# A change to a kernel

A Trainium2 kernel in raw Bass. Each change is traced through the code before it is run; then its result is given, and at the end why.

## The inputs

From the reference program:

~~~python
D_MODEL = 2048
BATCH = 1
SEQ = 256
DEPTH = 1
EPS = 1e-6
CHUNK = 128
A_GROUPS = 8
A_WIDTH = 1024
A_GROUP_DIM = A_WIDTH // A_GROUPS
B_WIDTH = 1024
SHORT_CONV = 3
ATTN_HEADS = 8
ATTN_HEAD_DIM = 128
C_WIDTH = ATTN_HEADS * ATTN_HEAD_DIM
IDX_HEADS = 16
IDX_HEAD_DIM = 64
TOPK_MAX = 256
Q_BLOCK = 128
NUM_BUCKETS = 32
MAX_DISTANCE = 128
NEG_INF = -1e30
SECTION_SIZES = (
    A_WIDTH, A_WIDTH, A_WIDTH,
    B_WIDTH, B_WIDTH, B_WIDTH, B_WIDTH,
    C_WIDTH, C_WIDTH, C_WIDTH, C_WIDTH,
    IDX_HEADS * IDX_HEAD_DIM, IDX_HEAD_DIM, IDX_HEADS,
    D_MODEL, D_MODEL, D_MODEL,
)
IN_COLS = 18512
kernel_name = "hybrid_gated_sgu_shortconv_dsa"
_drawn_inputs = setup_inputs
def setup_inputs(seed: int = 0) -> dict:
    key = jax.random.key(seed)
    ks = jax.random.split(key, 14)
    f32 = jnp.float32
    nrm = lambda k, shape, s: jax.random.normal(k, shape, f32) * s
    return {
        "x": nrm(ks[0], (BATCH, SEQ, D_MODEL), 1.0),
        "norm_g": 1.0 + nrm(ks[1], (DEPTH, D_MODEL), 0.02),
        "w_in": nrm(ks[2], (DEPTH, D_MODEL, IN_COLS), D_MODEL ** -0.5),
        "a_ws": nrm(ks[3], (DEPTH, A_GROUPS, CHUNK, CHUNK), CHUNK ** -0.5),
        "a_b": 1.0 + nrm(ks[4], (DEPTH, A_GROUPS, CHUNK), 0.1),
        "b_conv": nrm(ks[5], (DEPTH, SHORT_CONV, B_WIDTH), SHORT_CONV ** -0.5),
        "p_a": nrm(ks[6], (DEPTH, A_WIDTH, D_MODEL), A_WIDTH ** -0.5),
        "p_b": nrm(ks[7], (DEPTH, B_WIDTH, D_MODEL), B_WIDTH ** -0.5),
        "p_c": nrm(ks[8], (DEPTH, C_WIDTH, D_MODEL), C_WIDTH ** -0.5),
        "w_o": nrm(ks[9], (DEPTH, D_MODEL, D_MODEL), D_MODEL ** -0.5),
        "rel_bias": nrm(ks[10], (NUM_BUCKETS, ATTN_HEADS), 0.5),
        "final_g": 1.0 + nrm(ks[11], (D_MODEL,), 0.02),
    }
def setup_inputs(seed=0):
    import zlib
    import numpy as np
    out = dict(_drawn_inputs(seed))
    spreads = {}
    factors = {'norm_g': 3.01, 'final_g': 8.444, 'a_b': 5.079, 'rel_bias': 4.338}
    for name, (base, spread) in spreads.items():
        noise = np.random.default_rng([zlib.crc32(name.encode()), seed]).standard_normal(out[name].shape)
        drawn = base * np.exp(spread * noise) if base else spread * noise
        out[name] = __import__('jax').numpy.asarray(drawn.astype(out[name].dtype))
    for name, factor in factors.items():
        out[name] = (out[name] * factor).astype(out[name].dtype)
    return out
~~~

## The kernel

This version passes the check below. Parts that the changes do not touch are left out, as marked.

~~~python
from contextlib import ExitStack
import concourse.bass as bass
from concourse import mybir
F32 = mybir.dt.float32
F32R = mybir.dt.float32r
ACT = mybir.ActivationFunctionType
ALU = mybir.AluOpType
AX_X = mybir.AxisListType.X
P = 128
SEQ = 256
D = 2048
T = SEQ // P
KD = D // P
WIDTH = 1024
KW = WIDTH // P
HEADS = 8
IDX_HEADS = 16
IDX_DIM = 64
TOPK = 64
BUCKETS = 32
MAX_DISTANCE = 128
TAPS = 3
SKEW = 3 * P
EPS = 1e-6
NEG = -1e30
TAKEN = -3e38
SCALE = float(P) ** -0.5
WARM_UP = 14
PIECES = [(0, 256), (256, 512), (512, 1024), (1024, 1536), (1536, 2048)]
N = 512
RING = 4
KS = 2
SUB = KD // KS
SUBP = KW // KS
A_U, A_V, A_Z = 0, 1024, 2048
B_G, B_C, B_X, B_Z = 3072, 4096, 5120, 6144
C_Q, C_K, C_V, C_Z = 7168, 8192, 9216, 10240
I_Q, I_K = 11264, 12288
G_A, G_B, G_C = 12368, 14416, 16464
IKW = IDX_DIM + IDX_HEADS
# ... lines 41 to 55 left out
SUBO = SUBP0 + 4 * 3 * SUBP
CH1, CH2, CH3, CH4, CH5, CH6, CH7, CHP, CHO = 0, 4, 12, 14, 18, 26, 34, 36, 48
Q, K, V, BG, BX, BZ = 0, 2, 4, 6, 8, 10
EARLY = 12
CZ, IQ, BC, AZ, YB, AU, AV, GB, GC, GA = 0, 2, 2, 2, 2, 4, 6, 6, 10, 14
KEEP = 18
def trunk(nc, x, norm_g, w_in, a_ws, a_b, b_conv, p_a, p_b, p_c, w_o, rel_bias, final_g,
          flip, buckets, out):
    table_dram = nc.dram_tensor("bias_table", (HEADS, SKEW), F32).ap()
    rows = lambda w: w.rearrange("(k p) n -> p k n", p=P)
    w_in_v, w_o_v = rows(w_in[0]), rows(w_o[0])
    p_v = [rows(p_c[0]), rows(p_a[0]), rows(p_b[0])]
    x_v = x[0].rearrange("(t p) d -> p t d", p=P)
    out_v = out[0].rearrange("(t p) d -> p t d", p=P)
    with ExitStack() as ctx:
        def sb(name, shape, dt=F32):
            return ctx.enter_context(nc.sbuf_tensor(name, shape, dt))
        def sem(name):
            return ctx.enter_context(nc.semaphore(name))
        raw = sb("raw", [P, RING, KS * N])
        wh = sb("wh", [P, RING, KS * N], F32R)
        wl = sb("wl", [P, RING, KS * N], F32R)
        hh = sb("hh", [P, KD, SEQ], F32R)
        hl = sb("hl", [P, KD, SEQ], F32R)
        guard = nc.sbuf_tensor("early", [P, T, EARLY * N], F32)
# ... lines 81 to 86 left out
        ident = sb("ident", [P, P])
# ... lines 88 to 93 left out
        psum = ctx.enter_context(nc.psum_tensor("psum", [P, 8, N], F32))
        acc = [psum[:, t] for t in range(T)]
        bank = [psum[:, 2 + i] for i in range(6)]
        acc_p = [[psum[:, T * b + t] for t in range(T)] for b in range(3)]
        bank_m = [psum[:, 6 + i] for i in range(2)]
        def section(buf, slot, n=2):
            return buf[:, :, slot * N:(slot + n) * N]
        def chunk(buf, slot, t):
            return buf[:, t, bass.ds(slot * N, N)]
        def block(buf, slot, i):
            return buf[:, :, bass.ds(slot * N + i * P, P)]
        def blk(ap):
            return ap.rearrange("p (a c) -> p a c", c=P)
        x_s = section(keep, 4, 4)
        squared = section(keep, 0, 4)
        g_s = early[0:KD, 1, N:N + P]
        g_t = early[:, 1, 2 * N:2 * N + KD]
        one = early[:, 1, 3 * N:3 * N + 1]
        one_root = early[:, 1, 3 * N + 1:3 * N + 2]
        ikw_acc = psum[0:IKW, 2, 0:SEQ]
        row_acc = psum[0:IDX_DIM, 2, SEQ:]
        x_t = [psum[:, 2 + k // 2 % 6, k % 2 * SEQ:(k % 2 + 1) * SEQ] for k in range(KD)]
        diag = early[:, 1, 4 * N:4 * N + SEQ]
        ones = early[:, 1, 5 * N:5 * N + IDX_DIM]
        inv_row = early[0:IDX_DIM, 1, 6 * N:6 * N + SEQ]
        ws_s = early[:, 0, 0:KW * P]
        small = early[:, 0, 2048:2048 + P]
        onehot = early[0:BUCKETS, 0, 2560:2560 + SKEW]
        rel = early[0:BUCKETS, 0, 3072:3072 + HEADS]
        table = early[0:HEADS, 0, 3584:3584 + SKEW]
        iw_n = early[:, 0, 4096:4096 + T * IDX_HEADS]
# ... lines 125 to 147 left out
        ssq = stats[:, 22:32].rearrange("p (t c) -> p t c", t=T)
        var, root, inv, tmp2 = stats[:, 32:34], stats[:, 34:36], stats[:, 36:38], stats[:, 38:40]
        rest, warm = stats[:, 40:42], stats[:, 42:43]
        x_loaded = [sem(f"x_loaded{i}") for i in range(len(PIECES))]
        g_loaded = sem("g_loaded")
        ident_ready, small_loaded = sem("ident_ready"), sem("small_loaded")
        raw_loaded = [sem(f"raw_loaded{s}") for s in range(RING)]
        high_split = sem("high_split")
        low_split = sem("low_split")
        sub_used = sem("sub_used")
        tile0_done = sem("tile0_done")
        evac = [sem(f"evac{t}") for t in range(T)]
        sq_done, var_done, root_done = sem("sq_done"), sem("var_done"), sem("root_done")
        norm_step = sem("norm_step")
        const_ready, gt_done, gt_ready = sem("const_ready"), sem("gt_done"), sem("gt_ready")
        diag_ready, row_done, ik_ready = sem("diag_ready"), sem("row_done"), sem("ik_ready")
        xt_done, hh_ready, hl_ready = sem("xt_done"), sem("hh_ready"), sem("hl_ready")
        iws_ready, iwt_done, iw_ready = sem("iws_ready"), sem("iwt_done"), sem("iw_ready")
        small_done, small_ready, ws_masked = sem("small_done"), sem("small_ready"), sem("ws_masked")
# ... lines 167 to 189 left out
        def _(sp):
            def load_x(i):
                c = slice(*PIECES[i])
                sp.dma_start(x_s[:, :, c], x_v[:, :, c]).then_inc(x_loaded[i], 16)
            def load_first(g):
                sp.dma_start(raw[:, g].rearrange("p (k c) -> p k c", k=KS),
                             w_in_v[:, KS * g:KS * g + KS, C_Z:C_Z + N]).then_inc(raw_loaded[g], 16)
            def load(n, slot, k0, weights, col):
                sp.wait_ge(low_split, n - RING + 1)
                sp.dma_start(raw[:, slot].rearrange("p (k c) -> p k c", k=KS),
                             weights[:, k0:k0 + KS, bass.ds(col, N)]).then_inc(raw_loaded[slot], 16)
            load_first(0)
            load_x(0)
            load_x(1)
            load_first(1)
            load_x(2)
            load_first(2)
            load_first(3)
            load_x(3)
            load_x(4)
            for g in range(RING, SUB):
                load(g, g % RING, KS * g, w_in_v, C_Z)
            for n in range(2):
                sp.wait_ge(low_split, SUB + n - RING + 1)
                sp.dma_start(raw[:, n, 0:KW * IKW].rearrange("p (k c) -> p k c", k=KW),
                             w_in_v[:, n * KW:(n + 1) * KW, I_K:I_K + IKW]).then_inc(raw_loaded[n], 16)
            for g in range(SUB):
                load(SUB1 + SUB + g, (SUB1 + g) % RING, KS * g, w_in_v, C_Z + N)
            first = SUB1 + 2 * SUB
# ... lines 219 to 223 left out
            with sp.Fori(0, 4) as j:
                for b in range(3):
                    for g in range(SUBP):
                        n = SUBP * b + g
                        load(SUBP0 + 3 * SUBP * j + n, (SUB1 + n) % RING, KS * g, p_v[b], N * j)
            sp.wait_ge(yt_done, 8)
            sp.wait_ge(yl_ready, 12)
            sp.dma_start(x_o, x_v).then_inc(xo_loaded, 16)
            with sp.Fori(0, 4) as j:
                for g in range(SUB):
                    load(SUBO + SUB * j + g, (SUB1 + g) % RING, KS * g, w_o_v, N * j)
            sp.wait_ge(merge_ready, 4 * T)
            sp.dma_start(fg_all, final_g.unsqueeze(0).to_broadcast([P, D])).then_inc(fg_loaded, 16)
            for i in range(2):
                half = slice(i * WIDTH, (i + 1) * WIDTH)
                sp.wait_ge(y_ready[i], 2)
                sp.dma_start(out_v[:, 0, half], y_out[:, 0, half]).then_inc(stored, 16)
            for i, c in enumerate((slice(3 * N, 4 * N), slice(0, N))):
                sp.wait_ge(y_ready[0], 3 + i)
                sp.dma_start(out_v[:, 1, c], y_out[:, 1, c]).then_inc(stored, 16)
            sp.wait_ge(stored, 16 * 4)
            sp.wait_ge(y_stored, 16)
        @block_.gpsimd
        def _(pool):
            pool.memset(ident[:], 0.0).then_inc(ident_ready, 1)
            pool.wait_ge(ident_ready, 1)
            pool.affine_select(out=ident[:], in_=ident[:], compare_op=ALU.not_equal, fill=1.0, base=0,
                               pattern=[[-1, P]], channel_multiplier=1).then_inc(ident_ready, 1)
            pool.wait_ge(x_loaded[2], 16)
            pool.dma_start(rel, rel_bias).then_inc(small_loaded, 16)
            pool.dma_start(small[0:KW], a_b[0]).then_inc(small_loaded, 16)
            pool.dma_start(small[KW:KW + TAPS * KW], b_conv[0].rearrange("r (k c) -> (r k) c", c=P)).then_inc(small_loaded, 16)
            pool.dma_start(onehot, buckets).then_inc(small_loaded, 16)
            pool.dma_start(flip_s[:], flip).then_inc(small_loaded, 16)
            pool.dma_start(ws_s.rearrange("p (g s) -> p g s", g=KW), a_ws[0].rearrange("g t s -> t g s")).then_inc(small_loaded, 16)
            pool.wait_ge(table_ready, 1)
            pool.dma_start(table_dram, table).then_inc(table_stored, 16)
            pool.wait_ge(table_stored, 16)
            pool.dma_start(bias, bass.AP(table_dram.tensor, 0, [[1, P], [SKEW, HEADS], [1, SEQ]])).then_inc(bias_loaded, 16)
            pool.wait_ge(small_ready, 4)
            pool.affine_select(out=ws_t[:], in_=ws_t[:], compare_op=ALU.is_ge, fill=0.0, base=0,
                               pattern=[[0, KW], [1, P]], channel_multiplier=-1).then_inc(ws_masked, 1)
            pool.wait_ge(score_step, 1 + 4 * HEADS)
            for i, c in enumerate((0, SEQ)):
                pool.affine_select(out=score[:, c:c + P], in_=score[:, c:c + P], compare_op=ALU.is_ge, fill=NEG,
                                   base=P - 1, pattern=[[-1, P]], channel_multiplier=-1).then_inc(score_masked, 1)
            pool.wait_ge(mask_ready, 1)
            for c in (0, SEQ):
                pool.affine_select(out=mask[:, c:c + P], in_=mask[:, c:c + P], compare_op=ALU.is_ge, fill=NEG,
                                   base=P - 1, pattern=[[-1, P]], channel_multiplier=-1).then_inc(bias_masked, 1)
            pool.wait_ge(bias_masked, 2)
            pool.wait_ge(bias_loaded, 16)
            for h in range(HEADS):
                pool.tensor_tensor(bias_m[:, h, 0:P], bias[:, h, P:SEQ], mask[:, 0:P], ALU.add).then_inc(bias_masked, 1)
                pool.tensor_tensor(bias_m[:, h, P:], bias[:, h], mask[:, P:], ALU.add).then_inc(bias_masked, 1)
            pool.wait_ge(fg_loaded, 16)
            for j in range(4):
                for t in range(T if j < 3 else 1):
                    c = slice(j * N, (j + 1) * N)
                    pool.wait_ge(xo_ready[t], j + 1)
                    pool.tensor_tensor(y_out[:, t, c], x_o[:, t, c], fg_all[:, c], ALU.mult).then_inc(xf_ready, 1)
        @block_.scalar
        def _(act):
            def split(n, slot, turn, width=KS * N):
                act.wait_ge(raw_loaded[slot], 16 * (turn + 1))
                act.copy(wh[:, slot, 0:width], raw[:, slot, 0:width]).then_inc(high_split, 1)
            def split_ahead(base, it, per, g):
                act.wait_ge(sub_used, base + per * it + g + 1)
                split(0, (SUB1 + g) % RING, (base - SUB1) // RING + (per // RING) * it + (SUB1 + g) // RING + 1)
            def move(q, dst):
                act.wait_ge(tile0_done, q + 1)
                act.activation(dst, acc[0], ACT.Copy, scale=inv[:, 0:1]).then_inc(evac[0], 1)
            act.dma_start(g_s, norm_g.rearrange("o (k c) -> (o k) c", c=P)).then_inc(g_loaded, 16)
            act.wait_ge(const_ready, 1)
            act.activation(one_root, one, ACT.Sqrt)
            def square(t, i):
                half = slice(i * WIDTH, (i + 1) * WIDTH)
                act.activation(squared[:, t, half], x_s[:, t, half], ACT.Square, scale=D ** -0.5,
                               accum_out=ssq[:, t, i:i + 1]).then_inc(sq_done, 1)
            act.wait_ge(gt_done, 1)
            act.copy(g_t, bank[5][:, 0:KD]).then_inc(gt_ready, 1)
            split(0, 0, 0)
            act.wait_ge(gt_ready, 1)
            for j in range(SUB):
                act.wait_ge(xt_done, j + 1)
                for k in range(KS * j, KS * j + KS):
                    act.activation(hh[:, k], x_t[k], ACT.Copy, scale=g_t[:, k:k + 1]).then_inc(hh_ready, 1)
                if j in (3, 4):
                    act.wait_ge(x_loaded[j - 1], 16)
                    square(j - 3, 0)
                if j in (5, 6):
                    act.wait_ge(x_loaded[4], 16)
                    square(j - 5, 1)
                if j < SUB - 1:
                    if j + 1 >= RING:
                        act.wait_ge(sub_used, j + 2 - RING)
                    split(j + 1, (j + 1) % RING, (j + 1) // RING)
            act.wait_ge(var_done, 1)
            act.activation(root, var, ACT.Sqrt).then_inc(root_done, 1)
            for n in range(2):
                act.wait_ge(sub_used, SUB + n - RING + 1)
                split(SUB + n, n, 2, KW * IKW)
            act.wait_ge(sub_used, SUB - 1)
            split(SUB1 + SUB, 2, 2)
            act.wait_ge(inv_ready, 1)
            move(CH1, chunk(keep, CZ, 0))
            act.wait_ge(sub_used, SUB)
            split(SUB1 + SUB + 1, 3, 2)
            act.wait_ge(sub_used, SUB + 1)
            split(SUB1 + SUB + 2, 0, 3)
            act.wait_ge(sub_used, SUB + 2)
            act.mul(iw_s, ikw_acc[IDX_DIM:IKW], IDX_HEADS ** -0.5 * IDX_DIM ** -0.5).then_inc(iws_ready, 1)
            split(SUB1 + SUB + 3, 1, 3)
            act.wait_ge(small_done, 3)
            act.copy(ab_t[:], bank[1][:, 0:KW]).then_inc(small_ready, 1)
            act.copy(conv_t[:], bank[1][:, KW:KW + TAPS * KW].rearrange("p (r k) -> p r k", r=TAPS)).then_inc(small_ready, 1)
            for i in range(2):
                act.copy(ws_t[:, 4 * i:4 * i + 4], blk(bank[2 + i])).then_inc(small_ready, 1)
            act.wait_ge(table_done, 1)
            act.copy(table, bank[4][0:HEADS, 0:SKEW]).then_inc(table_ready, 1)
            act.wait_ge(iwt_done, 1)
            for t in range(T):
                act.activation(iw_n[:, t * IDX_HEADS:(t + 1) * IDX_HEADS], bank[5][:, t * IDX_HEADS:(t + 1) * IDX_HEADS],
                               ACT.Copy, scale=inv[:, t:t + 1]).then_inc(iwn_ready, 1)
            with act.Fori(1, 4) as c:
                for g in range(SUB):
# ... lines 350 to 352 left out
            act.wait_ge(iwf_done, 1)
            act.copy(iw[:], bank[5][:, 0:T * IDX_HEADS].rearrange("p (t h) -> p t h", t=T)).then_inc(iw_ready, 1)
            act.wait_ge(table_stored, 16)
            def relus(i):
                act.wait_ge(index_done, i + 1)
                act.wait_ge(score_step, 4 * i + 1)
                for h in range(2):
                    act.activation(relu[:, h], bank[1 + h][:, 0:384], ACT.Relu).then_inc(relu_ready, 1)
# ... lines 361 to 393 left out
            def heads_in(v):
                for w, slot in enumerate((Q, K)):
                    act.copy(qk_s[:, w], block(early, slot, v)).then_inc(qk_ready, 1)
            def heads_turned(v):
                act.wait_ge(qkt_done, v + 1)
                act.copy(qk_t, bank[0]).then_inc(qkt_ready, 1)
            def exponents(v):
                act.wait_ge(soft_step, 4 * v + 4)
                if first_visit(v) >= 1:
                    act.wait_ge(probt_done, v)
                for i, part_ in enumerate((slice(0, P), slice(P, 384))):
                    act.activation(prob[:, part_], logit[:, part_], ACT.Exp, bias=nmax[:, i:i + 1],
                                   accum_out=rowsum[:, i:i + 1]).then_inc(prob_ready, 1)
            def attention_chunk(c):
                for g in range(SUB):
                    if g == 0:
                        heads_in(c)
                    if g == 2:
                        heads_turned(c)
                    if g == 4 and first_visit(c) >= 1:
                        exponents(c - 1)
                    if g == SUB - 1:
                        move(CH5 + c, chunk(keep, AZ + c, 0))
                    split_ahead(SUB5, c, SUB, g)
# ... lines 418 to 424 left out
            def mixing_chunk(c):
                for g in range(SUB):
                    if g == 0:
                        for w, slot in enumerate((BX, BG)):
                            act.copy(cg_s[:, w], block(early, slot, c)).then_inc(cg_ready, 1)
                        act.copy(wsg, ws_t[:, bass.ds(c, 1)].rearrange("p a t -> p (a t)")).then_inc(wsg_ready, 1)
                    if g == 4 and first_visit(c) == 0:
                        exponents(7)
                    if g == SUB - 1:
                        move(CH6 + c, chunk(keep, GC + c, 0))
                    split_ahead(SUB6, c, SUB, g)
# ... lines 436 to 458 left out
            def high_merged(j, i):
                act.wait_ge(mt_done, 2 * j + i + 1)
                act.copy(hh[:, bass.ds(4 * j + 2 * i, 2)], bank_m[i].rearrange("p (k t) -> p k t", k=2)).then_inc(mh_ready, 1)
            def outputs(j, first):
                for n in range(3 * SUBP):
                    if n % SUBP == 0:
                        gate = (GC, GA, GB)[n // SUBP]
                        here = keep[:, :, bass.ds((gate + j) * N, N)]
                        act.activation(here, here, ACT.Sigmoid).then_inc(sig_ready, 1)
                    if n in (2, 3) and not first:
                        high_merged(j - 1, n - 2)
                    split_ahead(SUBP0, j, 3 * SUBP, n)
# ... lines 471 to 473 left out
            def squares(j, t):
                act.wait_ge(xo_ready[t], j + 1)
                act.activation(part[:, t], x_o[:, t, bass.ds(j * N, N)], ACT.Square, scale=D ** -0.5,
                               accum_out=ssq[:, t, bass.ds(j, 1)]).then_inc(ssq_ready, 1)
# ... lines 478 to 487 left out
            for g in range(SUB - RING):
# ... lines 489 to 491 left out
                split_ahead(SUBO, 3, SUB, g)
            def root_of_row(t, last):
                act.activation(root[:, t:t + 1], ssq[:, t, last:last + 1], ACT.Sqrt, bias=rest[:, t:t + 1]).then_inc(root_done, 1)
            act.activation(warm, inv[:, 0:1], ACT.Sqrt)
            squares(3, 0)
# ... lines 497 to 501 left out
            for i in (2, 3):
                here = y_out[:, 0, i * N:(i + 1) * N]
                act.activation(here, here, ACT.Copy, scale=inv[:, 0:1]).then_inc(y_ready[1], 1)
            act.wait_ge(rest_ready, 2)
            act.wait_ge(last_ready, 1)
            root_of_row(1, 4)
            act.wait_ge(inv_ready, 3)
            for i in (1, 2):
                here = y_out[:, 1, i * N:(i + 1) * N]
                act.activation(here, here, ACT.Copy, scale=inv[:, 1:2]).then_inc(y_ready[1], 1)
            act.wait_ge(y_ready[1], 4)
            act.dma_start(out_v[:, 1, N:3 * N], y_out[:, 1, N:3 * N]).then_inc(y_stored, 16)
        @block_.vector
        def _(dve):
            def split(n, slot, width=KS * N):
                dve.wait_ge(high_split, n + 1)
                dve.tensor_tensor(wl[:, slot, 0:width], raw[:, slot, 0:width], wh[:, slot, 0:width].bitcast(F32),
                                  ALU.subtract).then_inc(low_split, 1)
            def split_ahead(base, it, per, g):
                split(base + per * it + g + RING, (SUB1 + g) % RING)
            def move(q, last, dst):
                dve.wait_ge(sub_used, last + 1)
                dve.tensor_scalar(dst, acc[1], inv[:, 1:2], None, ALU.mult).then_inc(evac[1], 1)
            steps = [0]
            dve.memset(one, 1.0).then_inc(const_ready, 1)
            dve.memset(ones, 1.0).then_inc(diag_ready, 1)
            split(0, 0)
            dve.wait_ge(ident_ready, 2)
            dve.wait_ge(gt_ready, 1)
            for j in range(SUB):
                dve.wait_ge(hh_ready, KS * j + KS)
                for k in range(KS * j, KS * j + KS):
                    dve.scalar_tensor_tensor(hl[:, k], x_t[k], g_t[:, k:k + 1], hh[:, k].bitcast(F32),
                                             ALU.mult, ALU.subtract).then_inc(hl_ready, 1)
                if j == SUB - 1:
                    dve.wait_ge(sq_done, 2 * T)
                    dve.scalar_tensor_tensor(var, ssq[:, :, 0], EPS, ssq[:, :, 1], ALU.add, ALU.add).then_inc(var_done, 1)
                if j < SUB - 1:
                    split(j + 1, (j + 1) % RING)
            dve.wait_ge(root_done, 1)
            dve.reciprocal(inv, root).then_inc(norm_step, 1)
            dve.wait_ge(norm_step, 1)
            dve.wait_ge(var_done, 1)
            dve.tensor_tensor(tmp2, inv, var, ALU.mult).then_inc(norm_step, 1)
            dve.wait_ge(norm_step, 2)
            dve.tensor_tensor(tmp2, tmp2, inv, ALU.mult).then_inc(norm_step, 1)
            dve.wait_ge(norm_step, 3)
            dve.tensor_scalar(tmp2, tmp2, -0.5, 1.5, ALU.mult, ALU.add).then_inc(norm_step, 1)
            dve.wait_ge(norm_step, 4)
            dve.tensor_tensor(inv, inv, tmp2, ALU.mult).then_inc(inv_ready, 1)
            steps[0] = 4
            dve.wait_ge(inv_ready, 1)
            for t in range(T):
                dve.tensor_scalar(diag[:, t * P:(t + 1) * P], ident[:], inv[:, t:t + 1], None, ALU.mult).then_inc(diag_ready, 1)
            for n in range(2):
                split(SUB + n, n, KW * IKW)
# ... lines 558 to 574 left out
            def scores(i):
                for h in range(2):
                    dve.wait_ge(relu_ready, 2 * i + h + 1)
                    for t, s in enumerate((slice(0, P), slice(P, 384))):
                        if t == 0:
                            dve.wait_ge(score_step, 4 * i + 2 * h + 1)
                        dve.scalar_tensor_tensor(score[:, s], relu[:, h, s], iw[:, t, bass.ds(2 * i + h, 1)],
                                                 score[:, s], ALU.mult, ALU.add).then_inc(score_step, 1)
            def index_chunk(c, before, after):
                for g in range(SUB):
                    if g == 4 and before:
                        scores(c - 1)
                    if g == SUB - 1:
                        move(0, SUB2 + SUB * c + g, chunk(early, c, 1))
                    split_ahead(SUB2, c, SUB, g)
                    if g == SUB - 1 and after:
                        scores(c)
# ... lines 592 to 622 left out
            def logits_masked(v):
                dve.wait_ge(logit_done, v + 1)
                dve.scalar_tensor_tensor(logit, bank[1][:, 0:384], SCALE,
                                         bias_m[:, bass.ds(v, 1)].rearrange("p a s -> p (a s)"),
                                         ALU.mult, ALU.add).then_inc(soft_step, 1)
                dve.wait_ge(soft_step, 4 * v + 1)
                dve.reduce_max(tmp2[:, 0:1], logit[:, 0:P], AX_X).then_inc(soft_step, 1)
                dve.reduce_max(tmp2[:, 1:2], logit[:, P:], AX_X).then_inc(soft_step, 1)
                dve.wait_ge(soft_step, 4 * v + 3)
                dve.tensor_scalar(nmax, tmp2, -1.0, None, ALU.mult).then_inc(soft_step, 1)
            def normalised(v):
                dve.wait_ge(prob_ready, 2 * v + 2)
                dve.reciprocal(rrow, rowsum).then_inc(rrow_ready, 1)
                dve.wait_ge(rrow_ready, v + 1)
                for t, s in enumerate((slice(0, P), slice(P, 384))):
                    dve.tensor_scalar(prob[:, s], prob[:, s], rrow[:, t:t + 1], None, ALU.mult).then_inc(norm_prob, 1)
            def probs_turned(v):
                dve.wait_ge(probt_done, v + 1)
                dve.tensor_copy(prob_t, bank[2][:, 0:384]).then_inc(probt_ready, 1)
            def gated(v):
                dve.wait_ge(pv_done, v + 1)
                here = block(keep, CZ, v)
                dve.tensor_tensor(here, bank[3][:, 0:SEQ].rearrange("p (t s) -> p t s", t=T), here,
                                  ALU.mult).then_inc(yc_step, 1)
            def attention_step(g, v, i):
                if g == 2 and 2 <= i < 10:
                    probs_turned(v - 2)
                if g == 3 and 1 <= i < 9:
                    logits_masked(v - 1)
                if g == 5 and 1 <= i < 9:
                    normalised(v - 1)
                if g == 6 and 3 <= i < 11:
                    gated(v - 3)
            def attention_chunk(c):
                for g in range(SUB):
                    attention_step(g, c, first_visit(c))
                    if g == SUB - 1:
                        move(0, SUB5 + SUB * c + g, chunk(keep, AZ + c, 1))
                    split_ahead(SUB5, c, SUB, g)
# ... lines 662 to 715 left out
            def low_merged(j, i):
                dve.wait_ge(mh_ready, 2 * j + i + 1)
                here = bass.ds(4 * j + 2 * i, 2)
                dve.tensor_tensor(hl[:, here], bank_m[i].rearrange("p (k t) -> p k t", k=2), hh[:, here].bitcast(F32),
                                  ALU.subtract).then_inc(ml_ready, 1)
# ... lines 721 to 743 left out
            def residual(j, t):
                here = x_o[:, t, bass.ds(j * N, N)]
                dve.tensor_tensor(here, psum[:, bass.ds(T * j + t, 1)].rearrange("p a n -> p (a n)"), here,
                                  ALU.add).then_inc(xo_ready[t], 1)
# ... lines 748 to 787 left out
            def scale(t, i):
                here = y_out[:, t, i * N:(i + 1) * N]
                dve.tensor_scalar(here, here, inv[:, t:t + 1], None, ALU.mult).then_inc(y_ready[0], 1)
# ... lines 791 to 801 left out
            for i in range(2):
# ... lines 803 to 810 left out
                dve.scalar_tensor_tensor(part[:, 1, 0:SEQ], x_o[:, 1, here], 1.0 / D, x_o[:, 1, here], ALU.mult, ALU.mult,
                                         accum_out=ssq[:, 1, 3 + i:4 + i]).then_inc(last_ready if i else norm_step, 1)
                if i == 0:
                    steps[0] += 1
                    dve.wait_ge(norm_step, steps[0])
                    dve.tensor_tensor(rest[:, 1:2], rest[:, 1:2], ssq[:, 1, 3:4], ALU.add).then_inc(rest_ready, 1)
            dve.wait_ge(rest_ready, 2)
            dve.wait_ge(last_ready, 1)
# ... lines 819 to 823 left out
        def _(pe):
            def product(n, slot, g, last, high, low, k0, q, ks=KS, free=None, dst=acc, tiles=range(T), close=False):
                pe.wait_ge(low_split, n + 1)
                w_h, w_l = (w[:, slot].rearrange("p (k c) -> p k c", k=ks) for w in (wh, wl))
                for t in tiles:
                    tok = slice(t * P, (t + 1) * P)
                    if g == 0 and free is not None:
                        pe.wait_ge(free[t], q)
                    for j in range(ks):
                        h, l = high[:, k0 + j, tok], low[:, k0 + j, tok]
                        start, stop = g == 0 and j == 0, (last or close and t == 1) and j == ks - 1
                        pe.matmul(dst[t], h, w_h[:, j], start=start, stop=False)
                        pe.matmul(dst[t], h, w_l[:, j], start=False, stop=False)
                        mm = pe.matmul(dst[t], l, w_h[:, j], start=False, stop=stop)
                    if last and t == 0:
                        mm.then_inc(tile0_done, 1)
                if T - 1 in tiles:
                    mm.then_inc(sub_used, 1)
            def transpose(dst, src, order=ident):
                return pe.transpose(dst, src, order[:])
            pe.wait_ge(ident_ready, 2)
            for i in range(WARM_UP):
                transpose(bank[4][:, 0:P], ident[:])
            pe.wait_ge(g_loaded, 16)
            pe.transpose(bank[5][:, 0:KD], g_s, ident[0:KD, 0:KD]).then_inc(gt_done, 1)
            def transpose_x(j):
                pe.wait_ge(x_loaded[(0, 1, 2, 2, 3, 3, 4, 4)[j]], 16)
                if j == 5:
                    pe.wait_ge(gt_ready, 1)
                if j >= 6:
                    pe.wait_ge(hl_ready, KS * (j - 6) + KS)
                for k in range(KS * j, KS * j + KS):
                    for t in range(T):
                        mm = transpose(x_t[k][:, t * P:(t + 1) * P], x_s[:, t, k * P:(k + 1) * P])
                mm.then_inc(xt_done, 1)
            def first_product():
                w_h, w_l = (w[:, 0].rearrange("p (k c) -> p k c", k=KS) for w in (wh, wl))
                pe.wait_ge(high_split, 1)
                pe.wait_ge(hh_ready, KS)
                for j in range(KS):
                    for t in range(T):
                        pe.matmul(acc[t], hh[:, j, t * P:(t + 1) * P], w_h[:, j], start=j == 0, stop=False)
                pe.wait_ge(low_split, 1)
                for j in range(KS):
                    for t in range(T):
                        pe.matmul(acc[t], hh[:, j, t * P:(t + 1) * P], w_l[:, j], start=False, stop=False)
                pe.wait_ge(hl_ready, KS)
                for j in range(KS):
                    for t in range(T):
                        mm = pe.matmul(acc[t], hl[:, j, t * P:(t + 1) * P], w_h[:, j], start=False, stop=False)
                mm.then_inc(sub_used, 1)
            transpose_x(0)
            transpose_x(1)
            first_product()
            for g in range(1, SUB):
                for j in {1: (2, 3), 2: (4,), 3: (5,), 4: (6,), 5: (7,)}.get(g, ()):
                    transpose_x(j)
                pe.wait_ge(hl_ready, KS * g + KS)
                product(g, g % RING, g, g == SUB - 1, hh, hl, KS * g, 0)
            for k in range(KD):
                n, i = k // KW, k % KW
                if i == 0:
                    pe.wait_ge(low_split, SUB + n + 1)
                w_h, w_l = (w[:, n, i * IKW:(i + 1) * IKW] for w in (wh, wl))
                pe.matmul(ikw_acc, w_h, hh[:, k], start=k == 0, stop=False)
                pe.matmul(ikw_acc, w_l, hh[:, k], start=False, stop=False)
                mm = pe.matmul(ikw_acc, w_h, hl[:, k], start=False, stop=k == KD - 1)
                if k == KW - 1:
                    mm.then_inc(sub_used, 1)
            mm.then_inc(sub_used, 1)
            pe.wait_ge(diag_ready, 1 + T)
            pe.matmul(row_acc, ones, diag, start=True, stop=True).then_inc(row_done, 1)
            some = KW + TAPS * KW
            pe.wait_ge(small_loaded, 16 * 6)
            pe.transpose(bank[1][:, 0:some], small[0:some], ident[0:some, 0:some]).then_inc(small_done, 1)
            for i in range(2):
                for j in range(4):
# ... lines 901 to 914 left out
            def index(i):
                pe.wait_ge(iqt_ready, i + 1)
                for h in range(2):
                    half = slice(h * IDX_DIM, (h + 1) * IDX_DIM)
                    pe.matmul(bank[1 + h][:, 0:P], iq_t[half, 0:P], ik_t[half, 0:P], start=True, stop=True)
                    mm = pe.matmul(bank[1 + h][:, P:384], iq_t[half, P:SEQ], ik_t[half], start=True, stop=True)
                mm.then_inc(index_done, 1)
            def index_chunk(c, before, after):
                for g in range(SUB):
                    product(SUB2 + SUB * c + g, (SUB1 + g) % RING, g, g == SUB - 1, hh, hl, KS * g, CH2 + c, free=evac)
                    if g == 1:
                        if before:
                            index(c - 1)
                        pe.wait_ge(iq_ready, c + 1)
                        for t in range(T):
                            mm = transpose(bank[0][:, t * P:(t + 1) * P], iq_s[:, t], flip_s)
                        mm.then_inc(iqt_done, 1)
                    if g == 5 and after:
                        index(c)
# ... lines 934 to 943 left out
            def values(v, i):
                pe.wait_ge(probt_ready, v + 1)
                if i >= 1:
                    pe.wait_ge(yc_step, v)
                vs = [early[:, t, bass.ds(V * N + v * P, P)] for t in range(T)]
                pe.matmul(bank[3][:, 0:P], prob_t[:, 0:P], vs[0], start=True, stop=True)
                pe.matmul(bank[3][:, P:SEQ], prob_t[:, P:SEQ], vs[0], start=True, stop=False)
                pe.matmul(bank[3][:, P:SEQ], prob_t[:, SEQ:384], vs[1], start=False, stop=True).then_inc(pv_done, 1)
            def logits(v, i):
                pe.wait_ge(qkt_ready, v + 1)
                if i >= 1:
                    pe.wait_ge(soft_step, 4 * v - 3)
                pe.matmul(bank[1][:, 0:P], qk_t[:, 0:P], qk_t[:, SEQ:SEQ + P], start=True, stop=True)
                pe.matmul(bank[1][:, P:384], qk_t[:, P:SEQ], qk_t[:, SEQ:], start=True, stop=True).then_inc(logit_done, 1)
            def turn_probs(v):
                pe.wait_ge(norm_prob, 2 * v + 2)
                for i in range(3):
                    mm = transpose(bank[2][:, i * P:(i + 1) * P], prob[:, i * P:(i + 1) * P], flip_s)
                mm.then_inc(probt_done, 1)
            def turn_heads(v):
                pe.wait_ge(qk_ready, 2 * v + 2)
                for w in range(2):
                    for t in range(T):
                        mm = transpose(bank[0][:, (2 * w + t) * P:(2 * w + t + 1) * P], qk_s[:, w, t], ident if w else flip_s)
                mm.then_inc(qkt_done, 1)
            def attention_natives(v, i):
                if 3 <= i < 11:
                    values(v - 3, i - 3)
                if 1 <= i < 9:
                    logits(v - 1, i - 1)
            def attention_turns(v, i):
                if 2 <= i < 10:
                    turn_probs(v - 2)
                if i < 8:
                    turn_heads(v)
            def attention_chunk(c):
                for g in range(SUB):
                    product(SUB5 + SUB * c + g, (SUB1 + g) % RING, g, g == SUB - 1, hh, hl, KS * g, CH5 + c, free=evac)
                    if g == 1:
                        attention_natives(c, first_visit(c))
                        attention_turns(c, first_visit(c))
# ... lines 985 to 1026 left out
            def transpose_merged(j):
                pe.wait_ge(merge_ready, T * j + T)
                for i in range(2):
                    for k in range(2):
                        for t in range(T):
                            mm = transpose(bank_m[i][:, (2 * k + t) * P:(2 * k + t + 1) * P],
                                           merged[:, t, (2 * i + k) * P:(2 * i + k + 1) * P])
                    mm.then_inc(mt_done, 1)
            def outputs(j, first):
                for n in range(3 * SUBP):
                    b, g = n // SUBP, n % SUBP
                    free = evac if b == 0 or not first else None
                    product(SUBP0 + 3 * SUBP * j + n, (SUB1 + n) % RING, g, g == SUBP - 1, yh, yl,
                            b * KW + KS * g, CHP + 3 * j + b - (0 if first else 2), free=free, dst=acc_p[b])
                    if n == 1 and not first:
                        transpose_merged(j - 1)
# ... lines 1043 to 1046 left out
            def acc_o(j):
                return [psum[:, bass.ds(T * j + t, 1)].rearrange("p a n -> p (a n)") for t in range(T)]
# ... lines 1049 to 1074 left out
def first_visit(c):
    return c if isinstance(c, int) else 3
def yl_after(i):
    n = 2 * i + 1
    return (n + 1) // 2 + (n + 2) // 4
_INS = ['x', 'norm_g', 'w_in', 'a_ws', 'a_b', 'b_conv', 'p_a', 'p_b', 'p_c', 'w_o', 'rel_bias', 'final_g']
def _constants():
    import numpy as np
    eye = np.eye(P, dtype=np.float32)
    dist = np.maximum(SEQ - 1 - np.arange(SKEW), 0)
    exact = BUCKETS // 2
    large = exact + (np.log(np.maximum(dist, 1) / exact) / np.log(MAX_DISTANCE / exact) * (BUCKETS - exact)).astype(np.int64)
    bucket = np.where(dist < exact, dist, np.minimum(large, BUCKETS - 1))
    onehot = (np.arange(BUCKETS)[:, None] == bucket[None]).astype(np.float32)
    return {"flip": np.ascontiguousarray(eye[::-1]), "buckets": onehot}
def kernel(**inputs):
    import numpy as np
    import concourse.bacc as bacc
    from concourse.bass_utils import run_bass_kernel_spmd
    nc = bacc.Bacc("TRN2", target_bir_lowering=False, num_devices=1)
    arrays = {name: np.ascontiguousarray(inputs[name]) for name in _INS}
    arrays.update(_constants())
    args = [nc.dram_tensor(name, a.shape, F32, kind="ExternalInput").ap() for name, a in arrays.items()]
    out = nc.dram_tensor("out", (1, SEQ, D), F32, kind="ExternalOutput").ap()
    trunk(nc, *args, out)
    r = run_bass_kernel_spmd(nc, [arrays], core_ids=[0])
    return r.results[0]["out"]
~~~

## The check

Each version is built for the chip and then run in the instruction-level simulator with its race detector on. The run must end, and the outputs must be finite and agree with the reference within bounds. A version can fail by a data race, a semaphore race, a deadlock, NaN or inf, wrong values, a read of memory that it has not written, or a refusal by the build. The simulator fills memory that was never written with NaN and refuses most reads of bytes that still belong to an earlier tile.

## Change 1, to the kernel above

~~~diff
--- before.py
+++ after.py
@@ -26,7 +26,9 @@
 TAKEN = -3e38
 SCALE = float(P) ** -0.5
 WARM_UP = 14
-PIECES = [(0, 256), (256, 512), (512, 1024), (1024, 1536), (1536, 2048)]
+WARM_MORE = 6
+PIECES = [(0, 128), (128, 256), (256, 512), (512, 768), (768, 1024), (1024, 1536), (1536, 2048)]
+FINE = 2
 N = 512
 RING = 4
 KS = 2
@@ -154,6 +156,8 @@
         raw_loaded = [sem(f"raw_loaded{s}") for s in range(RING)]
         high_split = sem("high_split")
         low_split = sem("low_split")
+        first_loaded = [sem(f"first_loaded{g}") for g in range(FINE)]
+        first_high, first_low = sem("first_high"), sem("first_low")
         sub_used = sem("sub_used")
         tile0_done = sem("tile0_done")
         evac = [sem(f"evac{t}") for t in range(T)]
@@ -198,15 +202,16 @@
                 sp.wait_ge(low_split, n - RING + 1)
                 sp.dma_start(raw[:, slot].rearrange("p (k c) -> p k c", k=KS),
                              weights[:, k0:k0 + KS, bass.ds(col, N)]).then_inc(raw_loaded[slot], 16)
-            load_first(0)
-            load_x(0)
-            load_x(1)
-            load_first(1)
-            load_x(2)
+            for g in range(FINE):
+                for k in range(KS):
+                    sp.dma_start(raw[:, g, k * N:(k + 1) * N],
+                                 w_in_v[:, KS * g + k, C_Z:C_Z + N]).then_inc(raw_loaded[g] if k else first_loaded[g], 16)
+            load_x(3)
             load_first(2)
+            load_x(4)
             load_first(3)
-            load_x(3)
-            load_x(4)
+            load_x(5)
+            load_x(6)
             for g in range(RING, SUB):
                 load(g, g % RING, KS * g, w_in_v, C_Z)
             for n in range(2):
@@ -249,7 +254,10 @@
             pool.wait_ge(ident_ready, 1)
             pool.affine_select(out=ident[:], in_=ident[:], compare_op=ALU.not_equal, fill=1.0, base=0,
                                pattern=[[-1, P]], channel_multiplier=1).then_inc(ident_ready, 1)
-            pool.wait_ge(x_loaded[2], 16)
+            for i in (1, 2):
+                c = slice(*PIECES[i])
+                pool.dma_start(x_s[:, :, c], x_v[:, :, c]).then_inc(x_loaded[i], 16)
+            pool.wait_ge(x_loaded[6], 16)
             pool.dma_start(rel, rel_bias).then_inc(small_loaded, 16)
             pool.dma_start(small[0:KW], a_b[0]).then_inc(small_loaded, 16)
             pool.dma_start(small[KW:KW + TAPS * KW], b_conv[0].rearrange("r (k c) -> (r k) c", c=P)).then_inc(small_loaded, 16)
@@ -293,6 +301,7 @@
             def move(q, dst):
                 act.wait_ge(tile0_done, q + 1)
                 act.activation(dst, acc[0], ACT.Copy, scale=inv[:, 0:1]).then_inc(evac[0], 1)
+            act.dma_start(x_s[:, :, slice(*PIECES[0])], x_v[:, :, slice(*PIECES[0])]).then_inc(x_loaded[0], 16)
             act.dma_start(g_s, norm_g.rearrange("o (k c) -> (o k) c", c=P)).then_inc(g_loaded, 16)
             act.wait_ge(const_ready, 1)
             act.activation(one_root, one, ACT.Sqrt)
@@ -302,22 +311,30 @@
                                accum_out=ssq[:, t, i:i + 1]).then_inc(sq_done, 1)
             act.wait_ge(gt_done, 1)
             act.copy(g_t, bank[5][:, 0:KD]).then_inc(gt_ready, 1)
-            split(0, 0, 0)
             act.wait_ge(gt_ready, 1)
-            for j in range(SUB):
-                act.wait_ge(xt_done, j + 1)
+            def high_x(k):
+                act.wait_ge(xt_done, k + 1)
+                act.activation(hh[:, k], x_t[k], ACT.Copy, scale=g_t[:, k:k + 1]).then_inc(hh_ready, 1)
+            for k in range(FINE * KS):
+                g, i = k // KS, k % KS
+                half = slice(i * N, (i + 1) * N)
+                act.wait_ge(raw_loaded[g] if i else first_loaded[g], 16)
+                act.copy(wh[:, g, half], raw[:, g, half]).then_inc(high_split if i else first_high, 1)
+                high_x(k)
+            for j in range(FINE, SUB):
                 for k in range(KS * j, KS * j + KS):
-                    act.activation(hh[:, k], x_t[k], ACT.Copy, scale=g_t[:, k:k + 1]).then_inc(hh_ready, 1)
-                if j in (3, 4):
-                    act.wait_ge(x_loaded[j - 1], 16)
-                    square(j - 3, 0)
-                if j in (5, 6):
+                    high_x(k)
+                if j >= RING:
+                    act.wait_ge(sub_used, j + 1 - RING)
+                split(j, j % RING, j // RING)
+                if j == 4:
                     act.wait_ge(x_loaded[4], 16)
-                    square(j - 5, 1)
-                if j < SUB - 1:
-                    if j + 1 >= RING:
-                        act.wait_ge(sub_used, j + 2 - RING)
-                    split(j + 1, (j + 1) % RING, (j + 1) // RING)
+                    square(0, 0)
+                if j == 5:
+                    act.wait_ge(x_loaded[6], 16)
+                    square(0, 1)
+                if j in (6, 7):
+                    square(1, j - 6)
             act.wait_ge(var_done, 1)
             act.activation(root, var, ACT.Sqrt).then_inc(root_done, 1)
             for n in range(2):
@@ -525,19 +542,25 @@
             steps = [0]
             dve.memset(one, 1.0).then_inc(const_ready, 1)
             dve.memset(ones, 1.0).then_inc(diag_ready, 1)
-            split(0, 0)
             dve.wait_ge(ident_ready, 2)
             dve.wait_ge(gt_ready, 1)
-            for j in range(SUB):
-                dve.wait_ge(hh_ready, KS * j + KS)
+            def low_x(k):
+                dve.wait_ge(hh_ready, k + 1)
+                dve.scalar_tensor_tensor(hl[:, k], x_t[k], g_t[:, k:k + 1], hh[:, k].bitcast(F32),
+                                         ALU.mult, ALU.subtract).then_inc(hl_ready, 1)
+            for k in range(FINE * KS):
+                g, i = k // KS, k % KS
+                half = slice(i * N, (i + 1) * N)
+                dve.wait_ge(*((high_split, g + 1) if i else (first_high, g + 1)))
+                dve.tensor_tensor(wl[:, g, half], raw[:, g, half], wh[:, g, half].bitcast(F32),
+                                  ALU.subtract).then_inc(low_split if i else first_low, 1)
+                low_x(k)
+            for j in range(FINE, SUB):
                 for k in range(KS * j, KS * j + KS):
-                    dve.scalar_tensor_tensor(hl[:, k], x_t[k], g_t[:, k:k + 1], hh[:, k].bitcast(F32),
-                                             ALU.mult, ALU.subtract).then_inc(hl_ready, 1)
-                if j == SUB - 1:
-                    dve.wait_ge(sq_done, 2 * T)
-                    dve.scalar_tensor_tensor(var, ssq[:, :, 0], EPS, ssq[:, :, 1], ALU.add, ALU.add).then_inc(var_done, 1)
-                if j < SUB - 1:
-                    split(j + 1, (j + 1) % RING)
+                    low_x(k)
+                split(j, j % RING)
+            dve.wait_ge(sq_done, 2 * T)
+            dve.scalar_tensor_tensor(var, ssq[:, :, 0], EPS, ssq[:, :, 1], ALU.add, ALU.add).then_inc(var_done, 1)
             dve.wait_ge(root_done, 1)
             dve.reciprocal(inv, root).then_inc(norm_step, 1)
             dve.wait_ge(norm_step, 1)
@@ -846,40 +869,51 @@
                 transpose(bank[4][:, 0:P], ident[:])
             pe.wait_ge(g_loaded, 16)
             pe.transpose(bank[5][:, 0:KD], g_s, ident[0:KD, 0:KD]).then_inc(gt_done, 1)
-            def transpose_x(j):
-                pe.wait_ge(x_loaded[(0, 1, 2, 2, 3, 3, 4, 4)[j]], 16)
-                if j == 5:
+            for i in range(WARM_MORE):
+                transpose(bank[4][:, 0:P], ident[:])
+            def transpose_x(k):
+                pe.wait_ge(x_loaded[(0, 1, 2, 2, 3, 3, 4, 4, 5, 5, 5, 5, 6, 6, 6, 6)[k]], 16)
+                if k == 10:
                     pe.wait_ge(gt_ready, 1)
-                if j >= 6:
-                    pe.wait_ge(hl_ready, KS * (j - 6) + KS)
-                for k in range(KS * j, KS * j + KS):
+                if k >= 12:
+                    pe.wait_ge(hl_ready, k - 10 - k % 2)
+                for t in range(T):
+                    mm = transpose(x_t[k][:, t * P:(t + 1) * P], x_s[:, t, k * P:(k + 1) * P])
+                mm.then_inc(xt_done, 1)
+            def early_product(k0, count, slot, wait, last=False):
+                w_h, w_l = (w[:, slot].rearrange("p (k c) -> p k c", k=KS)[:, k0 % KS:k0 % KS + count] for w in (wh, wl))
+                high, low = wait
+                tok = [slice(t * P, (t + 1) * P) for t in range(T)]
+                pe.wait_ge(*high)
+                for j in range(count):
+                    pe.wait_ge(hh_ready, k0 + j + 1)
                     for t in range(T):
-                        mm = transpose(x_t[k][:, t * P:(t + 1) * P], x_s[:, t, k * P:(k + 1) * P])
-                mm.then_inc(xt_done, 1)
-            def first_product():
-                w_h, w_l = (w[:, 0].rearrange("p (k c) -> p k c", k=KS) for w in (wh, wl))
-                pe.wait_ge(high_split, 1)
-                pe.wait_ge(hh_ready, KS)
-                for j in range(KS):
-                    for t in range(T):
-                        pe.matmul(acc[t], hh[:, j, t * P:(t + 1) * P], w_h[:, j], start=j == 0, stop=False)
-                pe.wait_ge(low_split, 1)
-                for j in range(KS):
-                    for t in range(T):
-                        pe.matmul(acc[t], hh[:, j, t * P:(t + 1) * P], w_l[:, j], start=False, stop=False)
-                pe.wait_ge(hl_ready, KS)
-                for j in range(KS):
-                    for t in range(T):
-                        mm = pe.matmul(acc[t], hl[:, j, t * P:(t + 1) * P], w_h[:, j], start=False, stop=False)
-                mm.then_inc(sub_used, 1)
+                        pe.matmul(acc[t], hh[:, k0 + j, tok[t]], w_h[:, j], start=k0 + j == 0, stop=False)
+                pe.wait_ge(*low)
+                for t in range(T):
+                    for j in range(count):
+                        pe.matmul(acc[t], hh[:, k0 + j, tok[t]], w_l[:, j], start=False, stop=False)
+                pe.wait_ge(hl_ready, k0 + count)
+                for t in range(T):
+                    for j in range(count):
+                        mm = pe.matmul(acc[t], hl[:, k0 + j, tok[t]], w_h[:, j], start=False, stop=last and j == count - 1)
+                    if last and t == 0:
+                        mm.then_inc(tile0_done, 1)
+                return mm
             transpose_x(0)
             transpose_x(1)
-            first_product()
-            for g in range(1, SUB):
-                for j in {1: (2, 3), 2: (4,), 3: (5,), 4: (6,), 5: (7,)}.get(g, ()):
-                    transpose_x(j)
-                pe.wait_ge(hl_ready, KS * g + KS)
-                product(g, g % RING, g, g == SUB - 1, hh, hl, KS * g, 0)
+            for k in range(FINE * KS):
+                g, i = k // KS, k % KS
+                mm = early_product(k, 1, g, ((high_split, g + 1), (low_split, g + 1)) if i else ((first_high, g + 1), (first_low, g + 1)))
+                if i:
+                    mm.then_inc(sub_used, 1)
+                transpose_x(k + 2)
+            transpose_x(FINE * KS + 2)
+            transpose_x(FINE * KS + 3)
+            for g in range(FINE, SUB):
+                early_product(KS * g, KS, g % RING, ((high_split, g + 1), (low_split, g + 1)), last=g == SUB - 1).then_inc(sub_used, 1)
+                for k in range(KS * (g + 2), min(KS * (g + 3), KD)):
+                    transpose_x(k)
             for k in range(KD):
                 n, i = k // KW, k % KW
                 if i == 0:
~~~

### Trace

1. The diff in order.
- Constants: `WARM_MORE`, seven `PIECES`, `FINE = 2`.
- New semaphores: `first_loaded[0..1]`, `first_high`, `first_low`.
- SP: the w_in loads for slots 0 and 1 are cut into halves; x pieces 3 to 6 stay on SP.
- Pool: loads x pieces 1 and 2, and its small loads now wait on `x_loaded[6]`.
- ACT: loads x piece 0. The `wh` halves, `high_x(k)`, the splits and the squares are reordered.
- DVE: `wl` halves and `low_x(k)`; `var` moves behind the loop.
- PE: six more warm-ups in bank[4]; `transpose_x(k)` handles one k per `xt_done`; `early_product` replaces `first_product` and `product` for the first chunk.

2. Do the x pieces match the waits? k=0 is columns 0:128, piece 0. k=1 is piece 1. k=2,3 are 256:512, piece 2. k=4,5 use piece 3, k=6,7 piece 4, k=8..11 piece 5 and k=12..15 piece 6. The tuple `(0, 1, 2, 2, 3, 3, 4, 4, 5, 5, 5, 5, 6, 6, 6, 6)` agrees. Each piece has one DMA and its own semaphore, and every wait is for 16.

3. Raw slots 0 and 1. Half 0 raises `first_loaded[g]` to 16 and half 1 raises `raw_loaded[g]` to 16. ACT waits on the right one for each half. The next use of slot 0 is `split(4, 0, 1)`, which waits `raw_loaded[0] >= 32`, and that is half 1 plus load 4. Could load 4 overwrite a half still being read? SP waits `low_split >= 1`. That increment is on the DVE op for half 1, after the half 0 op in DVE's strict FIFO and behind `high_split >= 1` from ACT. Closed.

4. The new counts. `first_high` and `first_low` reach 1 at k=0 and 2 at k=2. `high_split` and `low_split` reach 1 at k=1, 2 at k=3, then 3..8 for j=2..7. `sub_used` gets one at k=1, one at k=3 and six from g=2..7, so 8. `tile0_done` gets one, at g=7, t=0. Later users (`SUB + n`, `CH1`) find the old totals.

5. Reuse of `wh` and `wl`. At j=4 ACT waits `sub_used >= 1`, after the k=1 product. The k=0 product came before it on PE, whose matmuls complete in program order. DVE's `split(4)` waits `high_split >= 5`, which follows that ACT wait. Last trip j=7 waits `sub_used >= 4`, and slot 3 was used by g=3, the fourth. Closed.

6. Is there a cycle? PE issues transposes 0 and 1, then product 0 and transpose 2, product 1 and 3, product 2 and 4, product 3 and 5, then 6 and 7. After g=2 come 8,9; after g=3, 10,11; after g=4, 12,13; after g=5, 14,15; after g=6 and g=7 the range is empty. ACT at j=4 needs `xt_done >= 10`, after product g=2, which needs split 2, already issued at j=2. At j=7 it needs 16 transposes, after g=5, whose split was at j=5. Transpose 12 waits `hl_ready >= 2` and 14 waits 4, both met early. No cycle.

7. Squares. `square(0, 0)` at j=4 reads pieces 0 to 4. ACT waits `x_loaded[4]`, and `xt_done >= 10` carries PE's waits on pieces 0 to 3. `square(0, 1)` reads pieces 5 and 6: `xt_done >= 12` carries piece 5 and the explicit wait covers 6. j=6,7 do `square(1, 0)` and `square(1, 1)`. `sq_done` reaches 4, which is what DVE awaits. Closed.

8. Accumulation. `start=k0 + j == 0` holds once per tile; `acc[0]` and `acc[1]` are banks 0 and 1. All three products cover each k, with `hh`, `hl`, `w_h`, `w_l` waited for. `stop` comes on the last low product per tile. For k=1 the view is `[:, 1:2]`, so the weight half is right.

9. PSUM regions of the x transposes. `x_t[k]` is `psum[:, 2 + k // 2 % 6, ...]`, so x_t[0] is bank 2 columns 0:256 and x_t[1] is bank 2 columns 256:512. Before, one `xt_done` covered both. Now `transpose_x(0)` ends with `mm.then_inc(xt_done, 1)`, and ACT's `high_x(0)` waits only `xt_done >= 1`. What keeps PE from writing x_t[1] while ACT reads x_t[0]? PE's `transpose_x(1)` waits only `x_loaded[1] >= 16`. Nothing makes PE wait for `hh_ready >= 1` before it; that wait stands in `early_product(0)`, after it. ACT before `high_x(0)` waits `first_loaded[0]`, not `xt_done >= 2`. The two are unordered, over all 128 partitions of one bank.

10. Does another pair share this? `low_x(0)` on DVE waits `hh_ready >= 1` and reads x_t[0], bank 2. ACT's `high_x(1)` reads x_t[1], bank 2, and waits only `raw_loaded[0]` and `xt_done >= 2`. Nothing orders them. The old DVE waited `KS * j + KS`, so both ACT reads of the bank were over. Later pairs behave alike: x_t[8] is bank 6 columns 0:256, and PE goes from transpose 8 to 9 with no wait while `high_x(8)` may start.

11. Is that a fault if the bytes are disjoint? The Trainium skill's PSUM page states that two engines on one bank and one 32-partition quadrant at once raise `PSUM_COLLISION`, disjoint columns and read against read included, and that PSUM must be guarded by bank × quadrant. Both pairs meet that. By contrast `row_acc` (partitions 0:64) and ACT's read of `ikw_acc[IDX_DIM:IKW]` (64:80) share bank 2 in different quadrants, so the old code gives no counterexample.

12. Reuse across k: x_t[12] and x_t[13] go back to bank 2 after `hl_ready >= 2`, so both old readers are done; x_t[14] and x_t[15] wait 4. x_t[10] uses bank 7, where `g_t` was read, and waits `gt_ready`. The warm-ups in bank 6 precede transpose 8 on PE. These are sound, and the wait rounded down to even k is bank-wise, unlike the first visits.

13. Operands: the half DMAs are [128, 512] on both sides, and ACT and Pool may issue plain DMAs. No refusal is seen. Index and mixing parts left out are untouched.

14. Weighing: counts, values and progress hold. The one fault is the unordered sharing of a bank, first PE's transpose 1 against ACT's read of x_t[0], then ACT against DVE. It exists whatever the schedule as a missing order, though a detector that looks only at bytes would miss it. The forecast is a PSUM bank conflict reported as a race.

Verdict before the run: it fails with a data race (chance of passing: 30 in 100).

### Result

The version failed with a data race.

~~~text
PsumBankConflict: PSUM bank conflict (core 0): Activation READ(psum) and the earlier PE WRITE(psum) both use PSUM bank 2, partitions 0-31, and nothing orders them: the earlier instruction is PE instruction #25 and engine Activation is only synchronized with PE instructions through #23.
Prior Instruction I-3739 :  PE Matmult out=[dt.float32@psum_set+1408:[[4096, 128], [1, 128]]] in=[dt.float32@ident_set:[[128, 128], [1, 128]], dt.float32@keep_set+11392:[[18432, 128], [1, 128]]] start_tensor_calc=True stop_tensor_calc=True is_transpose=True tile_size=(128, 128) tile_position=(0, 0)  update:S[xt_done]++1
Current Instruction I-1155 : ACT Activation wait:S[xt_done]>=1 out=[dt.float32r@hh_set:[[4096, 128], [1, 256]]] in=[dt.float32@psum_set+1024:[[4096, 128], [1, 256]], 0, dt.float32@early_set+7168:[[12288, 128], [1, 1]], 0] func=ActivationFunctionType.Copy  update:S[hh_ready]++1
~~~

## Trying a fix

Steps 9 and 10 found this: PE #25 is transpose 1, at +1408 in bank 2, against `high_x(0)` at +1024, which waits `xt_done >= 1`. A repair needs one bank per unfinished k; spreading `x_t` over six banks also separates ACT from DVE.

~~~diff
--- before.py
+++ after.py
@@ -115,5 +115,5 @@
         ikw_acc = psum[0:IKW, 2, 0:SEQ]
         row_acc = psum[0:IDX_DIM, 2, SEQ:]
-        x_t = [psum[:, 2 + k // 2 % 6, k % 2 * SEQ:(k % 2 + 1) * SEQ] for k in range(KD)]
+        x_t = [psum[:, 2 + k % 6, k // 6 % 2 * SEQ:(k // 6 % 2 + 1) * SEQ] for k in range(KD)]
         diag = early[:, 1, 4 * N:4 * N + SEQ]
         ones = early[:, 1, 5 * N:5 * N + IDX_DIM]
@@ -874,8 +874,8 @@
             def transpose_x(k):
                 pe.wait_ge(x_loaded[(0, 1, 2, 2, 3, 3, 4, 4, 5, 5, 5, 5, 6, 6, 6, 6)[k]], 16)
-                if k == 10:
+                if k == 5:
                     pe.wait_ge(gt_ready, 1)
-                if k >= 12:
-                    pe.wait_ge(hl_ready, k - 10 - k % 2)
+                if k >= 6:
+                    pe.wait_ge(hl_ready, k - 5)
                 for t in range(T):
                     mm = transpose(x_t[k][:, t * P:(t + 1) * P], x_s[:, t, k * P:(k + 1) * P])
~~~

A bank now repeats only at k + 6, and `hl_ready >= k - 5` puts both readers of the earlier block before that write. Bank 7 is first met at k = 5, after `gt_ready`. The new waits could deadlock, but transposes 6 and 7 need 1 and 2, and 14 and 15 need 9 and 10, counts that earlier products already awaited. What remains is a second fault hidden behind the first, in the startup or in left-out lines. Chance of passing: 88 in 100.

The patched version passed the check.

The run confirms that the patched version passes the whole check, with no bank conflict left in the simulated program; it was not run on a chip. The patch cures the fault and keeps per-k transposes. One bank per unfinished k is a sufficient repair and not a needed one: with the old placement, waits of ACT and DVE that cover both k of a bank, as before the change, would also order these accesses. No hunk was tested alone. The new `hl_ready` counts, such as 1 and 2 for transposes 6 and 7, were already awaited by earlier products, so they take away no overlap. The printed code shows no further place to mend.

## Why change 1 failed

The rule that decides the case is the one of the Trainium skill's PSUM page: two engines are kept apart by bank and 32-partition quadrant, not by columns. Before the change one `xt_done` covered both k of a bank, and DVE's `wait_ge(hh_ready, KS * j + KS)` held it behind both ACT reads.

Results on a chip can be harmed: that page measured a TensorE write overlapping a ScalarE read in one bank and quadrant as `PSUM_COLLISION`, with readers mostly getting wrong data. Whether this kernel's accesses overlap in time was not run.

The trace in hindsight. The forecast was right. Step 9 decided it, and step 11 supplied the bank and quadrant rule. The message settles the doubt left in step 14 about a detector that looks only at bytes.

The ACT and DVE pair of step 10, `low_x(0)` against `high_x(1)`, is real in the printed code but not shown by the message. The patched version does not have it, since x_t[1] moves to bank 3.

To carry over. When a semaphore that covered several pieces of one PSUM bank is split into one increment per piece, check every writer and reader on other engines by bank and quadrant, including reads against reads, and not by columns.
